# A change to a kernel

A Trainium2 kernel in Tile. Each change is traced through the code before it is run; then its result is given, and at the end why.

## The inputs

From the reference program:

~~~python
D_MODEL = 1024
BATCH = 1
SEQ = 512
DEPTH = 2
GRID_W = 64
CTX_LEN = 256
CONV_DIM = 512
CONV_K = 31
ML_HEADS = 4
ML_HEAD_DIM = 128
ML_DIM = ML_HEADS * ML_HEAD_DIM
ML_CHUNK = 128
MLA_HEADS = 8
QK_NOPE = 64
QK_ROPE = 32
V_HEAD = 64
Q_LORA = 768
KV_LORA = 256
ROPE_THETA = 10000.0
ROPE_FREQ = QK_ROPE // 4
MLA_SCALE = (QK_NOPE + QK_ROPE) ** -0.5
Q_BLOCK = 128
D_FF = 4 * D_MODEL
N_BRANCH = 3
LN_EPS = 1e-5
COLS = (2 * CONV_DIM, 3 * ML_DIM, ML_DIM, 4 * ML_HEADS, Q_LORA, KV_LORA, QK_ROPE, N_BRANCH * D_MODEL)
IN_SPLITS = tuple(int(s) for s in np.cumsum(COLS)[:-1])
N_IN = int(sum(COLS))
OFF_GIF = COLS[0] + COLS[1] + COLS[2]
kernel_name = 'hybrid_conv_mlstm_mla_block'
~~~

The reference program's inputs, by name, type and shape:

~~~text
x: float32 [1, 512, 1024]
c: float32 [1, 1024]
ctx: float32 [1, 256, 1024]
c_ctx: float32 [1024]
w_mod: float32 [2, 1024, 6144]
b_mod: float32 [2, 6144]
w_in: float32 [2, 1024, 7216]
b_in: float32 [2, 7216]
w_dw: float32 [2, 31, 512]
b_dw: float32 [2, 512]
conv_norm_g: float32 [2, 512]
conv_norm_b: float32 [2, 512]
w_conv_out: float32 [2, 512, 1024]
mlstm_norm_g: float32 [2, 512]
w_mlstm_out: float32 [2, 512, 1024]
q_norm_g: float32 [2, 768]
w_uq: float32 [2, 768, 768]
kv_norm_g: float32 [2, 256]
w_ukv: float32 [2, 256, 1024]
w_mla_out: float32 [2, 512, 1024]
w_out: float32 [2, 1024, 1024]
b_out: float32 [2, 1024]
ln1_g: float32 [2, 1024]
ln1_b: float32 [2, 1024]
w1: float32 [2, 1024, 4096]
b1: float32 [2, 4096]
w2: float32 [2, 4096, 1024]
b2: float32 [2, 1024]
ln2_g: float32 [2, 1024]
ln2_b: float32 [2, 1024]
~~~

## The kernel

This version passes the check below. Parts that the changes do not touch are left out, as marked.

~~~python
import math
import numpy as np
import concourse.bass as bass
import concourse.tile as tile
from concourse import mybir
F32 = mybir.dt.float32
F32R = mybir.dt.float32r
AF = mybir.ActivationFunctionType
OP = mybir.AluOpType
AX = mybir.AxisListType
L, D, S, SC = 2, 1024, 512, 256
T = S + SC
NT = T // 128
CD, CK, FF = 512, 31, 4096
MH = 4
AH, NOPE, ROPE, QK = 8, 64, 32, 96
QL, KVL = 768, 256
GRID_W, THETA = 64, 10000.0
EPS = 1e-5
ALPHA = (2 * L) ** 0.25
KSCALE = 128.0 ** -0.5
ASCALE = QK ** -0.5
BIG = 1e30
MT_VAL, MT_GATE, MT_K, MT_Q, MT_O, MT_CQ, MT_CKV, MT_G = 0, 4, 8, 12, 16, 20, 26, 28
N_MT = 52
VG0, VG1 = 272, 288
COLS = [("b_in", N_MT), ("b_mod", 48), ("w_dw", 4 * CK), ("b_dw", 4), ("cn_g", 4), ("cn_b", 4), ("ml_g", 4),
        ("qn_g", 6), ("kvn_g", 2), ("b_out", 8), ("ln1_g", 8), ("ln1_b", 8), ("b1", 32), ("b2", 8),
        ("ln2_g", 8), ("ln2_b", 8)]
OFF, _o = {}, 0
for _n, _w in COLS:
    OFF[_n] = _o
    _o += _w
N_COLS = _o
def build(tc, I, out, dbg=None):
    nc = tc.nc
    V, A, G, PE = nc.vector, nc.scalar, nc.gpsimd, nc.tensor
    from contextlib import ExitStack
    ctx = ExitStack()
    cp = ctx.enter_context(tc.tile_pool(name="const", bufs=1))
    wp = ctx.enter_context(tc.tile_pool(name="w", bufs=3))
    gp = ctx.enter_context(tc.tile_pool(name="gen", bufs=35))
    vp = ctx.enter_context(tc.tile_pool(name="v", bufs=12))
    mp = ctx.enter_context(tc.tile_pool(name="mw", bufs=8))
    sp = ctx.enter_context(tc.tile_pool(name="small", bufs=6))
    pp = ctx.enter_context(tc.tile_pool(name="psum", bufs=1, space=bass.MemoryType.PSUM))
    dp = ctx.enter_context(tc.tile_pool(name="dram", bufs=1, space=bass.MemoryType.DRAM))
    def slot(name, dt=F32):
        return gp.tile([128, T], dt, name=name, tag="s")
    def vtile(name):
        return vp.tile([128, 4, 129], F32, name=name, tag="v")
    def wtile(name):
        return mp.tile([128, 512], F32, name=name, tag="m")
    def pg():
        return pp.tile([128, T], F32, name="pg", tag="g", bufs=2)
    def pt():
        return pp.tile([128, 512], F32, name="pt", tag="t", bufs=4)
    def load(src, n):
        t = wp.tile([128, 1152], F32, name="wr", tag="wr")
        nc.sync.dma_start(t[:, :n], src)
        return t[:, :n]
    def mload(src):
        n = src.shape[1]
        t = mp.tile([128, 512], F32, name="ml", tag="m")
        nc.sync.dma_start(t[:, :n], src)
        return t[:, :n]
    def small(n, name, bufs=6):
        return sp.tile([128, n], F32, name=name, bufs=bufs)
    cst = cp.tile([128, 640], F32, name="cst")
    ident, mask_f, mask_b = cst[:, 0:128], cst[:, 128:256], cst[:, 256:384]
    sel_f, sel_b = cst[:, 384:512], cst[:, 512:640]
    cc = cp.tile([128, 8, 2], F32, name="cc")
    nc.sync.dma_start(cc, I["cvec"])
    rope_t = cp.tile([128, 4, 2, ROPE], F32, name="rope_t")
    cols = [cp.tile([128, N_COLS], F32, name=f"cols{l}") for l in range(L)]
    ones = cp.tile([128, 1], F32, name="ones")
    G.memset(ones, 1.0)
    mhalf = cp.tile([128, 4], F32, name="mhalf")
    G.memset(mhalf, -0.5)
    def col(l, name, i):
        o = OFF[name] + i
        return cols[l][:, o:o + 1]
    def colv(l, name, n):
        return cols[l][:, OFF[name]:OFF[name] + n]
    def late_loads():
        nc.sync.dma_start(cols[1], I["cols"][1])
        nc.sync.dma_start(rope_t, I["rope"])
    sil = cp.tile([128, 8, 32], F32, name="sil")
    G.memset(sil, 0.0)
    ct = small(16, "ct", 1)
    A.activation(ct, cc.rearrange("p a b -> p (a b)"), AF.Tanh, scale=0.5)
    ch = small(16, "ch", 1)
    V.tensor_scalar(ch, cc.rearrange("p a b -> p (a b)"), 0.5, None, op0=OP.mult)
    V.scalar_tensor_tensor(sil[:, :, 0:2], ct.rearrange("p (a b) -> p a b", b=2), 1.0,
                           ch.rearrange("p (a b) -> p a b", b=2), op0=OP.add, op1=OP.mult)
    MC = [cp.tile([128, 48, 2], F32, name=f"mod{l}") for l in range(L)]
    def mod_pieces(l, r, order=((0, 1, 2, 3),)):
        for gs in order:
            ps = pt()
            for k in range(8):
                for i, g in enumerate(gs):
                    w = wtile("wm")
                    c0 = r * 2048 + g * 512
                    nc.sync.dma_start(w, I["w_mod"][l, k * 128:(k + 1) * 128, c0:c0 + 512])
                    PE.matmul(ps[32 * i:32 * i + 32, :], sil[:, k, :], w, start=(k == 0), stop=(k == 7),
                              tile_position=(0, 32 * i))
                    if i % 2:
                        yield
            ng = len(gs)
            rows = wtile("modrows")
            A.copy(rows[:32 * ng], ps[:32 * ng])
            p2 = pt()
            for t in range(4):
                PE.transpose(p2[:, t * 32 * ng:(t + 1) * 32 * ng], rows[:32 * ng, t * 128:(t + 1) * 128],
                             ident[:32 * ng, :32 * ng])
            o = OFF["b_mod"] + r * 16
            st = gs[1] - gs[0]
            gsl = slice(gs[0], gs[-1] + 1, st)
            V.tensor_tensor(MC[l][:, r * 16:(r + 1) * 16, :].rearrange("p (g t) v -> p g t v", g=4)[:, gsl],
                            p2[:, :128 * ng].rearrange("p (t g j) -> p g t j", t=4, g=ng)[:, :, :, 0:2],
                            cols[l][:, o:o + 16].rearrange("p (g t o) -> p g t o", g=4, o=1)[:, gsl]
                            .to_broadcast([128, ng, 4, 2]), op=OP.add)
    def bc2(ap):
        n = ap.shape[1]
        return ap.rearrange("p (n o) -> p n o", o=1).to_broadcast([128, n, 2])
    def pcol(name):
        return cp.tile([128, 8, 2], F32, name=name)
    def affine(l, name, g, b, sc, sh):
        p, q = pcol(name + "p"), pcol(name + "q")
        V.scalar_tensor_tensor(p, sc, 1.0, bc2(g), op0=OP.add, op1=OP.mult)
        V.scalar_tensor_tensor(q, sc, 1.0, bc2(b), op0=OP.add, op1=OP.mult)
        V.tensor_tensor(q, q, sh, op=OP.add)
        return p, q
    def plan():
        for l in range(L):
            ng = 3 if l < L - 1 else 2
            fm = lambda i, e=V: (("fm", l, i), I["w_in_fm"][l, i], 1024, e)
            k4 = lambda nm, i: ((nm, l, i), I[nm][l, i], 1024, V)
            for j in range(4):
                yield fm(MT_VAL + j)
                yield fm(MT_GATE + j)
            for i, m in enumerate((VG0, VG0, VG1, VG1)):
                yield ("w_vg", l, i), I["w_vg"][l, i, :, :4 * m], 4 * m, V
            for i in range(MT_K, MT_K + 8):
                yield fm(i)
            for i in range(MT_G, MT_G + 24):
                yield fm(i, G)
            for i in range(MT_O, MT_O + 4):
                yield fm(i, G)
            for nm in ("w_co", "w_mo"):
                for i in range(4):
                    yield k4(nm, i)
            for i in (MT_CKV, MT_CKV + 1, *range(MT_CQ, MT_CQ + 6)):
                yield fm(i)
            for i in range(2):
                yield k4("w_ukv", i)
            for i in range(4):
                yield ("w_uq", l, i), I["w_uq"][l, i], 1152, V
            for i in range(4):
                yield k4("w_ao", i)
            for _ in range(ng):
                for i in range(8):
                    yield k4("w_out", i)
            for f in range(8):
                for j in range(4):
                    yield k4("w1", 4 * f + j)
                for _ in range(ng if f == 7 else 1):
                    for i in range(4):
                        yield ("w2", l, f, i), I["w2"][l, f, i], 1024, V
    LOOK = 2
    todo, staged = plan(), []
    def ahead(k):
        while len(staged) < k:
            p = next(todo, None)
            if p is None:
                return
            staged.append((p[0], wload(*p[1:])))
    def wget(*key):
        ahead(1)
        k, w = staged.pop(0)
        assert k == key, (k, key)
        ahead(LOOK)
        return w
    def wload(src, n, eng):
        r = wp.tile([128, 1152], F32, name="wr", tag="wr")
        nc.sync.dma_start(r[:, :n], src)
        h = wp.tile([128, 1152], F32R, name="wh", tag="wh")
        lo = wp.tile([128, 1152], F32R, name="wl", tag="wl")
        A.copy(h[:, :n], r[:, :n])
        eng.tensor_sub(lo[:, :n], r[:, :n], h[:, :n])
        return h, lo
    def mm3(ps, hs, ls, xh, xl, first, last):
        PE.matmul(ps, hs, xh, start=first, stop=False)
        PE.matmul(ps, hs, xl, start=False, stop=False)
        PE.matmul(ps, ls, xh, start=False, stop=last)
    def split(name, src, n):
        h, lo = slot(name + "h", F32R), slot(name + "l", F32R)
        A.copy(h[:, :n], src)
        V.tensor_sub(lo[:, :n], src, h[:, :n])
        return h, lo
    def gemm(w, koff, nk, act, spec):
        ps = pg()
        if isinstance(spec, int):
            spec = [(0, 512, 0), (512, spec, 512)][:1 + (spec > 512)]
        for c0, c1, o in spec:
            for k in range(nk):
                a, b = (koff + k) * 128, (koff + k + 1) * 128
                mm3(ps[:, o:o + c1 - c0], w[0][:, a:b], w[1][:, a:b], act[k][0][:, c0:c1], act[k][1][:, c0:c1],
                    k == 0, k == nk - 1)
        return ps
    def ln_groups(src, nk, groups, emit, base=0):
        for tts in groups:
            ns = []
            for tt in tts:
                c0 = tt * 128 - base
                pss, st = [], small(12, "st")
                for hf in range(nk // 4):
                    ps = pt()
                    for i in range(4):
                        PE.transpose(ps[:, i * 128:(i + 1) * 128], src[hf * 4 + i][:, c0:c0 + 128], ident)
                    V.bn_stats(st[:, hf * 6:(hf + 1) * 6], ps)
                    pss.append(ps)
                mv = small(2, "mv")
                V.bn_aggr(mv, st[:, :6 * (nk // 4)])
                rs = small(2, "rs")
                V.tensor_scalar(rs[:, 0:1], mv[:, 1:2], EPS, None, op0=OP.add)
                G.tensor_tensor(rs[:, 0:1], rs[:, 0:1], mhalf[:, 0:1], op=OP.pow)
                V.scalar_tensor_tensor(rs[:, 1:2], mv[:, 0:1], -1.0, rs[:, 0:1], op0=OP.mult, op1=OP.mult)
                row = []
                for ps in pss:
                    n = wtile("ln")
                    A.activation(n, ps, AF.Identity, bias=rs[:, 1:2], scale=rs[:, 0:1])
                    row.append(n)
                ns.append(row)
            if emit is None:
                yield tts, ns
                continue
            c0, c1 = tts[0] * 128, tts[-1] * 128 + 128
            for k in range(nk):
                ps = pt()
                for i, tt in enumerate(tts):
                    PE.transpose(ps[:, i * 128:(i + 1) * 128],
                                 ns[i][k // 4][:, (k % 4) * 128:(k % 4 + 1) * 128], ident)
                emit(k, c0, c1, ps[:, :c1 - c0])
        return
    def ln_fm(src, nk, groups, emit, base=0):
        for _ in ln_groups(src, nk, groups, emit, base):
            pass
    mods = iter(())
    def pull(k):
        for _ in range(k):
            next(mods, None)
    xs_dram = dp.tile([8, 128, T], F32, name="xs_dram")
    z_dram = dp.tile([3, 8, 128, T], F32, name="z_dram")
    from itertools import chain
    GX, GC = [0, 1, 2, 3], [4, 5]
    one_sc = pcol("one_sc")
    u = []
    xin = []
    for hf in range(2):
        pieces = mod_pieces(0, 0, ((hf, 2 + hf),))
        for _ in range(8):
            next(pieces)
        if not hf:
            nc.sync.dma_start(cst, I["consts"])
            nc.sync.dma_start(cols[0], I["cols"][0])
        next(pieces, None)
        for k in range(4 * hf, 4 * hf + 4):
            t = slot("x0")
            nc.sync.dma_start(t, I["xc"][k])
            xin.append(t)
            if k < 2:
                ahead(k + 1)
        k4 = slice(4 * hf, 4 * hf + 4)
        V.tensor_scalar(one_sc[:, k4], MC[0][:, 8 + 4 * hf:12 + 4 * hf, :], 1.0, None, op0=OP.add)
        for k in range(4 * hf, 4 * hf + 4):
            x0 = xin[k]
            uf = slot("uf")
            for v, (c0, c1) in enumerate(((0, S), (S, T))):
                A.activation(uf[:, c0:c1], x0[:, c0:c1], AF.Identity, bias=MC[0][:, k, v:v + 1],
                             scale=one_sc[:, k, v:v + 1])
            u.append(split("u", uf, T))
    late_loads()
    hbin = []
    for l in range(L):
        t = cp.tile([128, N_MT], F32, name=f"hbin{l}")
        V.tensor_scalar(t, colv(l, "b_in", N_MT), 0.5, None, op0=OP.mult)
        hbin.append(t)
    kb, bg = [], []
    for l in range(L):
        t = cp.tile([128, 4], F32, name=f"kb{l}")
        V.tensor_scalar(t, colv(l, "b_in", N_MT)[:, MT_K:MT_K + 4], KSCALE, None, op0=OP.mult)
        kb.append(t)
        t = cp.tile([128, 8], F32, name=f"bg{l}")
        V.tensor_tensor(t, colv(l, "b_in", N_MT)[:, MT_CQ:MT_CQ + 8], colv(l, "qn_g", 8), op=OP.mult)
        bg.append(t)
    hcn = []
    for l in range(L):
        t = cp.tile([128, 8], F32, name=f"hcn{l}")
        V.tensor_scalar(t, colv(l, "cn_g", 8), 0.5, None, op0=OP.mult)
        hcn.append(t)
    for l in range(L):
        full = l < L - 1
        n = T if full else S
        groups = [GX, GC] if full else [GX]
        qts = sum(groups, [])
        segs = [(0, S), (S, T)] if full else [(0, S)]
        tg_ = [([0, 1], 0, 0, 256), ([2, 3], 0, 256, 512)] + ([(GC, 1, S, T)] if full else [])
        split_spec = [(a, b, a) for _, _, a, b in tg_]
        if l == 0:
            mods = chain(mod_pieces(0, 1), mod_pieces(0, 2))
        B = lambda i: col(l, "b_in", i)
        HB = lambda i: hbin[l][:, i:i + 1]
        resid = I["xc"] if l == 0 else xs_dram
        def win(i, cols_n):
            return gemm(wget("fm", l, i), 0, 8, u, cols_n)
        bvg = cp.tile([128, VG0 + VG1], F32, name=f"bvg{l}", tag="bvg")
        nc.sync.dma_start(bvg, I["b_vg"][l:l + 1, :].to_broadcast([128, VG0 + VG1]))
        hc, ca = [], []
        for j in range(4):
            ps = win(MT_VAL + j, n)
            val = slot("val")
            A.activation(val[:, :n], ps[:, :n], AF.Identity, bias=HB(MT_VAL + j), scale=0.5)
            ps = win(MT_GATE + j, n)
            tg = slot("tg")
            A.activation(tg[:, :n], ps[:, :n], AF.Tanh, bias=HB(MT_GATE + j), scale=0.5)
            h = slot("hc")
            V.scalar_tensor_tensor(h[:, :n], tg[:, :n], 1.0, val[:, :n], op0=OP.add, op1=OP.mult)
            hc.append(h)
            pull(4)
        def conv_taps():
            for j in range(4):
                acc = slot("ca")
                ca.append(acc)
                wd = lambda t: col(l, "w_dw", j * CK + t)
                h = hc[j]
                V.tensor_scalar(acc[:, :n], h[:, :n], wd(15), col(l, "b_dw", j), op0=OP.mult, op1=OP.add)
                for d in [x for i in range(1, 16) for x in (-i, i)]:
                    for s0, s1 in ((0, S), (S, n)):
                        if s1 <= s0:
                            continue
                        a, b = max(s0, s0 - d), min(s1, s1 - d)
                        V.scalar_tensor_tensor(acc[:, a:b], h[:, a + d:b + d], wd(15 + d), acc[:, a:b],
                                               op0=OP.mult, op1=OP.add)
                    yield
        taps = conv_taps()
        def some_taps(k):
            for _ in range(k):
                next(taps, None)
        vt = []
        for tt in range(NT):
            t = vtile("vt")
            G.memset(t[:, :, 128:129], 1.0)
            vt.append(t)
        gt = slot("gt").rearrange("p (t j) -> p t j", t=NT)
        G.memset(gt, 0.0)
        kr = cp.tile([128, NT, ROPE], F32, name=f"kr{l}", tag="kr")
        for hf, w_n in ((0, VG0), (1, VG1)):
            ws = [wget("w_vg", l, hf * 2 + q) for q in range(2)]
            for tt in range(NT):
                ps = pg()
                t0 = tt * 128
                for k in range(8):
# ... lines 364 to 366 left out
                    o = ps[:, :w_n]
                    PE.matmul(o, uh[:, t0:t0 + 128], wh[:, a:b], start=(k == 0), stop=False)
                    PE.matmul(o, uh[:, t0:t0 + 128], wl[:, a:b], start=False, stop=False)
                    PE.matmul(o, ul[:, t0:t0 + 128], wh[:, a:b], start=False, stop=(k == 7))
                bo = hf * VG0
                V.tensor_tensor(vt[tt][:, 2 * hf:2 * hf + 2, 0:128], ps[:, 0:256].rearrange("p (h d) -> p h d", h=2),
                                bvg[:, bo:bo + 256].rearrange("p (h d) -> p h d", h=2), op=OP.add)
                if hf == 0:
                    V.tensor_tensor(gt[:, tt, :].rearrange("p (g j) -> p g j", g=4)[:, :, 0:4],
                                    ps[:, 256:272].rearrange("p (g j) -> p g j", g=4),
                                    bvg[:, 256:272].rearrange("p (g j) -> p g j", g=4), op=OP.add)
                else:
                    V.tensor_tensor(kr[:, tt, :], ps[:, 256:288], bvg[:, VG0 + 256:VG0 + 288], op=OP.add)
        R = slot("rows")
        for tts in ([0, 1, 2, 3], [4, 5]):
            ps = pt()
            for i, tt in enumerate(tts):
                PE.transpose(ps[:, i * 128:(i + 1) * 128], gt[:, tt, :], ident)
            c0, c1 = tts[0] * 128, tts[-1] * 128 + 128
            A.copy(R[:, c0:c1], ps[:, :c1 - c0])
        r36 = slice(0, 36)
        li, fr = R[r36], R[64:100]
# ... lines 389 to 391 left out
        A.activation(ab, ab, AF.Exp, scale=-1.0)
        ln = slot("lnr")[r36]
        A.activation(ln, ab, AF.Ln, bias=1.0)
        nd = slot("ndr")[r36]
        V.tensor_scalar(nd, ab, 1.0, None, op0=OP.add)
        V.scalar_tensor_tensor(nd, nd, 1.0, ab, op0=OP.subtract, op1=OP.subtract)
        V.tensor_scalar(lf, fr, 0.0, None, op0=OP.min)
        V.tensor_sub(lf, lf, ln)
        V.tensor_tensor(lf, lf, nd, op=OP.add)
# ... lines 401 to 403 left out
        for tt in range(NT):
            a, b = tt * 128, tt * 128 + 128
            V.tensor_tensor_scan(bc[0:4, a:b], lf[0:4, a:b], zero[0:4, a:b], 0.0, op0=OP.add, op1=OP.add)
            rv = slice(b - 1, a - 1 if a else None, -1)
            V.tensor_tensor_scan(bc[32:36, rv], lf[32:36, rv], zero[32:36, rv], 0.0, op0=OP.add, op1=OP.add)
        m = ln
# ... lines 410 to 412 left out
        V.tensor_tensor_scan(m[32:36, ::-1], lf[32:36, ::-1], li[32:36, ::-1], 0.0, op0=OP.add, op1=OP.max)
        mprev = small(NT, "mprev", 1)[r36]
        V.memset(mprev, 0.0)
        V.tensor_copy(mprev[0:4, 5:6], m[0:4, 639:640])
# ... lines 417 to 421 left out
        M_ = bc
        V.tensor_sub(M_, m, bc)
        mlast = small(NT, "mlast", 1)[r36]
        V.memset(mlast, 0.0)
        V.tensor_copy(mlast[0:4, :], M_[0:4, 127:768:128])
        V.tensor_copy(mlast[32:36, :], M_[32:36, 0:768:128])
        def chunks(ap):
            return ap.rearrange("p (t j) -> p t j", t=NT)
        def cbc(ap):
            return ap.rearrange("p (t o) -> p t o", o=1).to_broadcast([36, NT, 128])
        A_ = lf
        V.tensor_tensor(chunks(A_), cbc(mprev), chunks(M_), op=OP.subtract)
        A.activation(A_, A_, AF.Exp)
        W_ = zero
        V.tensor_tensor(chunks(W_), chunks(g_), cbc(mlast), op=OP.subtract)
        A.activation(W_, W_, AF.Exp)
        E_ = m
        A.activation(E_, m, AF.Exp, scale=-1.0)
        kinds = {}
        for name, src in (("g", g_), ("M", M_), ("A", A_), ("W", W_), ("E", E_)):
            ps = pt()
            for tt in range(NT):
                PE.transpose(ps[:, tt * 36:(tt + 1) * 36], src[:, tt * 128:(tt + 1) * 128], ident[r36, r36])
            c = cp.tile([128, NT, 2, 4], F32, name=f"col{name}{l}", tag=f"col{name}")
            pv = ps[:, :NT * 36].rearrange("p (t j) -> p t j", t=NT)
            for d in range(2):
                A.copy(c[:, :, d, :], pv[:, :, 32 * d:32 * d + 4])
            kinds[name] = c
        ast = cp.tile([128, 2, NT, 4], F32, name=f"ast{l}", tag="ast")
        for d, sel in ((0, sel_f), (1, sel_b)):
            ps = pt()
            PE.matmul(ps[:, :NT * 4], sel, kinds["A"][:, :, d, :], start=True, stop=True)
            V.tensor_copy(ast[:, d].rearrange("p t h -> p (t h)"), ps[:, :NT * 4])
        kT, qT = [], []
        for h in range(MH):
            ps = win(MT_K + h, T)
            t = slot("kT")
            A.activation(t, ps, AF.Identity, bias=kb[l][:, h:h + 1], scale=KSCALE)
            kT.append(t)
            pull(2)
        for h in range(MH):
            ps = win(MT_Q + h, n)
            t = slot("qT")
            A.activation(t[:, :n], ps[:, :n], AF.Identity, bias=B(MT_Q + h))
            qT.append(t)
            pull(2)
        pull(99)
        cst_ = [cp.tile([128, 4, 129], F32, name=f"cs{l}{d}", tag=f"cs{d}") for d in range(2)]
# ... lines 470 to 472 left out
        def mstep(j, d):
            tt = order[d][j]
            c0, c1 = tt * 128, tt * 128 + 128
            if tt in qts:
                ps = pt()
                for h in range(MH):
                    PE.transpose(ps[:, h * 128:(h + 1) * 128],
                                 kinds["M"][:, tt, d, h:h + 1].to_broadcast([128, 128]), ident)
                dm = wtile("dm")
                msk = (mask_f, mask_b)[d]
                V.tensor_tensor(dm.rearrange("p (h s) -> p h s", h=4), ps.rearrange("p (h s) -> p h s", h=4),
                                msk[:, None, :].to_broadcast([128, 4, 128]), op=OP.add)
                for h in range(MH):
                    A.activation(dm[:, h * 128:(h + 1) * 128], dm[:, h * 128:(h + 1) * 128], AF.Exp,
                                 bias=kinds["g"][:, tt, d, h:h + 1], scale=-1.0)
                ps = pt()
                for h in range(MH):
                    PE.matmul(ps[:, h * 128:(h + 1) * 128], kT[h][:, c0:c1], qT[h][:, c0:c1], start=True, stop=True)
                P = wtile("P")
                V.tensor_tensor(P, dm, ps, op=OP.mult)
                ndt = mp.tile([128, 4, 129], F32, name="ndt", tag="m")
# ... lines 494 to 563 left out
        def gate(b, mt):
            ps = win(MT_G + b * 8 + mt, n)
            t = slot("gt_")
            A.activation(t[:, :n], ps[:, :n], AF.Tanh, bias=HB(MT_G + b * 8 + mt), scale=0.5)
            return t
        sa = []
        def conv_emit(k, c0, c1, ps):
            w_ = c1 - c0
            if c0 == 0:
                sa.append((slot("sah", F32R), slot("sal", F32R)))
            th, y = wtile("th"), wtile("y")
            A.activation(th[:, :w_], ps, AF.Tanh, bias=hcn[l][:, 4 + k:5 + k], scale=hcn[l][:, k:k + 1])
            V.tensor_scalar(y[:, :w_], ps, hcn[l][:, k:k + 1], hcn[l][:, 4 + k:5 + k], op0=OP.mult, op1=OP.add)
            V.scalar_tensor_tensor(y[:, :w_], th[:, :w_], 1.0, y[:, :w_], op0=OP.add, op1=OP.mult)
            A.copy(sa[k][0][:, c0:c1], y[:, :w_])
            V.tensor_sub(sa[k][1][:, c0:c1], y[:, :w_], sa[k][0][:, c0:c1])
# ... lines 580 to 588 left out
        for h in range(MH):
# ... lines 590 to 592 left out
            ot.append(t)
        def merge(b, wname, act):
            for mp2 in range(4):
                w = wget(wname, l, mp2)
# ... lines 597 to 618 left out
        def latent(mt0, nt, gname, nn, scale):
# ... lines 620 to 633 left out
            r = cp.tile([128, NT], F32, name=f"r{gname}{l}", tag=f"r{gname}")
# ... lines 635 to 643 left out
        def rope(x, tt, nh):
            y = sp.tile([128, nh * ROPE], F32, name="ropey", bufs=2)
            yv = y.rearrange("p (h a s f) -> p h a s f", h=nh, a=2, s=2)
            c = rope_t[:, tt, 0, :]
            s_ = rope_t[:, tt, 1, :].rearrange("p (a s f) -> p a s f", a=2, s=2)
            for s in range(2):
                for a in range(2):
                    lo = a * 16 + (1 - s) * 8
                    V.tensor_tensor(yv[:, :, a, s, :], x[:, :, lo:lo + 8],
                                    s_[:, a, s, :][:, None, :].to_broadcast([128, nh, 8]), op=OP.mult)
            V.tensor_tensor(x, x, c[:, None, :].to_broadcast([128, nh, ROPE]), op=OP.mult)
            V.tensor_tensor(x, x, y.rearrange("p (h f) -> p h f", h=nh), op=OP.add)
        def head_T(raw, tts, h, name):
            hi, lo = slot(name + "h", F32R), slot(name + "l", F32R)
            for g4 in (tts[0:4], tts[4:6]):
                if not g4:
                    continue
                ps = pt()
                for i, tt in enumerate(g4):
                    PE.transpose(ps[:QK, i * 128:(i + 1) * 128], raw[tt][:, h * QK:(h + 1) * QK], ident)
                c0, c1 = g4[0] * 128, g4[-1] * 128 + 128
                A.copy(hi[:QK, c0:c1], ps[:QK, :c1 - c0])
                V.tensor_sub(lo[:QK, c0:c1], ps[:QK, :c1 - c0], hi[:QK, c0:c1])
            return hi, lo
# ... lines 668 to 675 left out
        for hf in range(2):
            w = wget("w_ukv", l, hf)
            for tt in range(NT):
# ... lines 679 to 689 left out
                else:
                    t = vp.tile([128, 512], F32, name="va", tag="v")
                    A.activation(t, ps[:, :512], AF.Copy, scale=rkv[:, tt:tt + 1])
                    va.append(t)
        heads = {}
        def prep(pr, i, what):
            h = 2 * pr + i
            heads[what, h] = head_T(qraw, qts, h, "qh") if what == "q" else head_T(kraw, list(range(NT)), h, "kh")
        for i in range(2):
            prep(0, i, "k")
        qraw = {tt: slot("qraw") for tt in qts}
        for hf in range(2):
            ws = [wget("w_uq", l, hf * 2 + q) for q in range(2)]
            for tt in qts:
                ps = pg()
                t0 = tt * 128
                for k in range(6):
                    wh, wl = ws[k // 3]
                    a, b = (k % 3) * 384, (k % 3 + 1) * 384
                    o = ps[:, :384]
                    PE.matmul(o, cq[k][0][:, t0:t0 + 128], wh[:, a:b], start=(k == 0), stop=False)
                    PE.matmul(o, cq[k][0][:, t0:t0 + 128], wl[:, a:b], start=False, stop=False)
                    PE.matmul(o, cq[k][1][:, t0:t0 + 128], wh[:, a:b], start=False, stop=(k == 5))
                A.activation(qraw[tt][:, hf * 384:(hf + 1) * 384], ps[:, :384], AF.Copy, scale=rq[:, tt:tt + 1])
                if tt < 4:
# ... lines 715 to 722 left out
        for pr in range(AH // 2):
            bl = []
            for tts, k0, k1 in [([0, 1], 0, NT), ([2, 3], 0, NT)] + ([([4, 5], 4, NT)] if full else []):
                B_ = Block()
                B_.pr, B_.tts, B_.k0, B_.nk, B_.left, B_.pts, B_.last = pr, tts, k0, k1 - k0, 4, None, False
                bl.append(B_)
            st = [[(B_, i, qi) for i in range(2) for qi in range(2)] for B_ in bl]
            order = st[0] + ([x for p in zip(st[1], st[2]) for x in p] if full else st[1])
            steps += [(pr, x) for x in order]
        def score(x):
            B_, i, qi = x
            qh, kh = heads["q", 2 * B_.pr + i], heads["k", 2 * B_.pr + i]
            tt = B_.tts[qi]
            ps, off = (pg(), 0) if B_.k0 == 0 else (pt(), 512)
            for c0, c1 in (((0, 512), (512, T)) if B_.k0 == 0 else ((512, T),)):
                mm3(ps[:, c0 - off:c1 - off], qh[0][:QK, tt * 128:tt * 128 + 128], qh[1][:QK, tt * 128:tt * 128 + 128],
                    kh[0][:QK, c0:c1], kh[1][:QK, c0:c1], True, True)
            return ps[:, :B_.nk * 128]
        def softmax(x, sv):
            B_, i, qi = x
            if B_.pts is None:
                B_.pts = [[(mp, vp)[h].tile([128, 2, 256], F32, name="PT", tag="mv"[h]) for _ in range(B_.nk // 2)]
                          for h in range(2)]
                B_.rc = small(4, "rc")
            w_ = B_.nk * 128
            mx = small(2, "mx")
            V.reduce_max(mx[:, 0:1], sv, axis=AX.X, negate=True)
            P = slot("Pa")
            A.activation(P[:, :w_], sv, AF.Exp, bias=mx[:, 0:1], accum_out=mx[:, 1:2])
            V.reciprocal(B_.rc[:, 2 * i + qi:2 * i + qi + 1], mx[:, 1:2])
            return P
        def turn(x, P):
            B_, i, qi = x
            for k4 in range(0, B_.nk, 4):
                kk = min(4, B_.nk - k4)
                p2 = pt()
                for y in range(kk):
                    PE.transpose(p2[:, y * 128:(y + 1) * 128], P[:, (k4 + y) * 128:(k4 + y + 1) * 128], ident)
                for y in range(0, kk, 2):
                    dst = B_.pts[i][(k4 + y) // 2][:, :, qi * 128:(qi + 1) * 128]
                    src = p2[:, y * 128:(y + 2) * 128].rearrange("p (k q) -> p k q", k=2)
                    if y == 0:
                        A.copy(dst, src)
                    else:
                        V.tensor_copy(dst, src)
            B_.left -= 1
        def values(B_):
            po = pt()
            for k in range(B_.nk):
                for i in range(2):
                    h = 2 * B_.pr + i
                    PE.matmul(po[64 * i:64 * i + 64, :256], va[B_.k0 + k][:, h * 64:h * 64 + 64],
                              B_.pts[i][k // 2][:, k % 2, :], start=(k == 0), stop=(k == B_.nk - 1),
                              tile_position=(0, 64 * i))
            p3 = pt()
            for y in range(4):
                PE.transpose(p3[:, y * 128:(y + 1) * 128], B_.rc[:, y:y + 1].to_broadcast([128, 128]), ident)
            rb = wtile("rb")
            for i in range(2):
                A.copy(rb[64 * i:64 * i + 64, :256], p3[64 * i:64 * i + 64, i * 256:(i + 1) * 256])
            c0, c1 = B_.tts[0] * 128, B_.tts[-1] * 128 + 128
            V.tensor_tensor(ofs[B_.pr][:, c0:c1], po[:, :256], rb[:, :256], op=OP.mult)
        AHEAD = 2
# ... lines 786 to 790 left out
        for i, (pr, x) in enumerate(steps):
            if i % per == 0:
                ofs.append(slot("of"))
            P = softmax(x, scores.pop(i))
            if pr + 1 < AH // 2 and i % per in (1, 2, 3, 4):
                prep(pr + 1, (i % per - 1) // 2, "kq"[(i % per - 1) % 2])
            if i + AHEAD < len(steps):
# ... lines 798 to 805 left out
        oT = ofs
        oT = [split("o", t[:, :n], n) for t in oT]
        mc = MC[l]
        g1h, gb1 = pcol(f"g1h{l}"), pcol(f"gb1{l}")
        V.tensor_scalar(g1h, mc[:, 16:24, :], 0.5, None, op0=OP.mult)
        V.tensor_tensor(gb1, mc[:, 16:24, :], bc2(colv(l, "b_out", 8)), op=OP.mult)
        up, uq = affine(l, f"u2{l}", colv(l, "ln1_g", 8), colv(l, "ln1_b", 8), mc[:, 32:40, :], mc[:, 24:32, :])
        ag, ab2 = cp.tile([128, 8], F32, name=f"ag{l}"), pcol(f"ab{l}")
# ... lines 814 to 816 left out
        def packed(m):
            ts = [slot("zp", F32R) for _ in range((m + 2) // 3)]
            return [ts[i // 3][:, i % 3 * 256:(i % 3 + 1) * 256] for i in range(m)]
        zg = []
        for _, _, c0, c1 in tg_:
            if c1 - c0 == 256:
                p = packed(16)
                zg.append([(p[2 * k], p[2 * k + 1]) for k in range(8)])
            else:
                zg.append([(slot("zh", F32R)[:, :c1 - c0], slot("zlo", F32R)[:, :c1 - c0]) for k in range(8)])
        for mp2 in range(4):
            w = wget("w_ao", l, mp2)
            for i in range(2):
                mt = 2 * mp2 + i
                ps = gemm(w, 4 * i, 4, oT, n)
                for (_, _, c0, c1), zz in zip(tg_, zg):
                    g = mload(z_dram[2, mt, :, c0:c1])
                    z0 = mload(z_dram[1, mt, :, c0:c1])
                    V.scalar_tensor_tensor(g, g, 1.0, ps[:, c0:c1], op0=OP.add, op1=OP.mult)
                    V.tensor_tensor(g, g, z0, op=OP.add)
                    A.copy(zz[mt][0], g)
                    V.tensor_sub(zz[mt][1], g, zz[mt][0])
        parts = [(0, 0, S), (1, S, T)][:len(groups)]
        acc = [None] * 8
        u2 = [None] * 8
        def norm1(k, c0, c1, ps):
            v = 0 if c0 < S else 1
            if c0 == 0:
                acc[k] = slot("acc")
                u2[k] = (slot("u2h", F32R), slot("u2l", F32R))
            uf = slot("uf")
            V.tensor_scalar(uf[:, c0:c1], ps, up[:, k, v:v + 1], uq[:, k, v:v + 1], op0=OP.mult, op1=OP.add)
            A.copy(u2[k][0][:, c0:c1], uf[:, c0:c1])
            G.tensor_sub(u2[k][1][:, c0:c1], uf[:, c0:c1], u2[k][0][:, c0:c1])
            A.activation(acc[k][:, c0:c1], ps, AF.Identity, bias=ab2[:, k, v:v + 1], scale=ag[:, k:k + 1])
        for (tts, v, c0, c1), zz in zip(tg_, zg):
            w_ = c1 - c0
            if w_ == 512:
                ts_ = [vp.tile([128, 512], F32, name="t1", tag="v") for _ in range(8)]
            else:
                tp = [vp.tile([128, 512], F32, name="t1", tag="v") for _ in range(4)]
                ts_ = [tp[k // 2][:, k % 2 * 256:(k % 2 + 1) * 256] for k in range(8)]
            for mt in range(8):
                ps = gemm(wget("w_out", l, mt), 0, 8, zz, [(0, w_, 0)])
                xr = mload(resid[mt, :, c0:c1])
                A.activation(xr, xr, AF.Identity, bias=gb1[:, mt, v:v + 1], scale=ALPHA)
                V.scalar_tensor_tensor(ts_[mt], ps[:, :w_], g1h[:, mt, v:v + 1], xr, op0=OP.mult, op1=OP.add)
            ln_fm(ts_, 8, [tts], norm1, c0)
        if full:
            mods = chain(*[mod_pieces(l + 1, r) for r in range(3)])
        FB, NF = 4, 8
        for f in range(NF):
            hid = []
            for j in range(FB):
                mt = f * FB + j
                first = mt < 2
                ps = gemm(wget("w1", l, mt), 0, 8, u2, split_spec if first else n)
                r = slot("r")
                A.activation(r[:, :n], ps[:, :n], AF.Relu, bias=col(l, "b1", mt))
                pull(1)
                V.tensor_tensor(r[:, :n], r[:, :n], r[:, :n], op=OP.mult)
                hid.append(split("hid", r[:, :n], n))
            if f < NF - 1:
                for mp2 in range(4):
                    w = wget("w2", l, f, mp2)
                    for i in range(2):
                        mt = 2 * mp2 + i
                        ps = gemm(w, 4 * i, 4, hid, n)
                        for v, c0, c1 in parts:
                            V.scalar_tensor_tensor(acc[mt][:, c0:c1], ps[:, c0:c1], mc[:, 40 + mt, v:v + 1],
                                                   acc[mt][:, c0:c1], op0=OP.mult, op1=OP.add)
                    pull(1)
        pull(99)
        if full:
            nmc = MC[l + 1]
            np_, nq_ = affine(l + 1, f"u1{l}", colv(l, "ln2_g", 8), colv(l, "ln2_b", 8), nmc[:, 8:16, :], nmc[:, 0:8, :])
        def last_w2(v, c0, c1):
            for mp2 in range(4):
                w = wget("w2", l, NF - 1, mp2)
                for i in range(2):
                    mt = 2 * mp2 + i
                    ps = gemm(w, 4 * i, 4, hid, [(c0, c1, 0)])
                    V.scalar_tensor_tensor(acc[mt][:, c0:c1], ps[:, :c1 - c0], mc[:, 40 + mt, v:v + 1],
                                           acc[mt][:, c0:c1], op0=OP.mult, op1=OP.add)
        if full:
            u = [None] * 8
            def norm2(k, c0, c1, ps):
                v = 0 if c0 < S else 1
                if c0 == 0:
                    u[k] = (slot("uh", F32R), slot("ul", F32R))
                if v == 0:
                    xn = slot("xn")
                    A.activation(xn[:, c0:c1], ps, AF.Identity, bias=col(l, "ln2_b", k), scale=col(l, "ln2_g", k))
                    nc.sync.dma_start(xs_dram[k, :, c0:c1], xn[:, c0:c1])
                uf = slot("uf")
                V.tensor_scalar(uf[:, c0:c1], ps, np_[:, k, v:v + 1], nq_[:, k, v:v + 1], op0=OP.mult, op1=OP.add)
                A.copy(u[k][0][:, c0:c1], uf[:, c0:c1])
                G.tensor_sub(u[k][1][:, c0:c1], uf[:, c0:c1], u[k][0][:, c0:c1])
            for tts, v, c0, c1 in tg_:
                last_w2(v, c0, c1)
                ln_fm(acc, 8, [tts], norm2)
        else:
            gb = []
            for i in range(2):
                for hf in range(2):
                    t = slot("gb")
                    nc.sync.dma_start(t[:, :512], I["ln2_row"][i:i + 1, hf * 512:(hf + 1) * 512].to_broadcast([128, 512]))
                    gb.append(t)
            for gi, (gtt, v, c0, c1) in enumerate(tg_):
                last_w2(v, c0, c1)
                for tts, ns in ln_groups(acc, 8, [gtt], None):
                    for tt, row in zip(tts, ns):
                        for hf in range(2):
                            o = hf * 512
                            e1 = V if gi and hf == 0 else G
                            e2 = V if gi else G
                            e1.tensor_tensor(row[hf], row[hf], gb[hf][:, :512], op=OP.mult)
                            e2.tensor_tensor(row[hf], row[hf], gb[2 + hf][:, :512], op=OP.add)
                            nc.sync.dma_start(out[tt * 128:(tt + 1) * 128, o:o + 512], row[hf])
    ctx.close()
def _kmaj(w, m):
    k, mm = w.shape
    return np.ascontiguousarray(w.reshape(k // 128, 128, mm // m, m).transpose(2, 1, 0, 3)).reshape(mm // m, 128, -1)
def pack(inp):
# ... lines 941 to 943 left out
    o["cvec"] = np.ascontiguousarray(np.stack([a["c"][0], a["c_ctx"]], -1).reshape(8, 128, 2).transpose(1, 0, 2))
    o["w_mod"] = np.ascontiguousarray(a["w_mod"])
    w = a["w_in"]
    c = np.cumsum([0, 2 * CD, 3 * 512, 512, 16, QL, KVL, ROPE, 3 * D])
# ... lines 948 to 952 left out
    gcols = np.concatenate([np.arange(gi, gi + 4), np.arange(gi + 8, gi + 12),
                            np.arange(gi + 4, gi + 8), np.arange(gi + 12, gi + 16)])
    i0 = np.concatenate([np.arange(v0, v0 + 256), gcols])
    i1 = np.concatenate([np.arange(v0 + 256, v0 + 512), np.arange(c[6], c[6] + ROPE)])
    b = a["b_in"]
    o["w_in_fm"] = np.stack([_kmaj(w[l][:, fidx], 128) for l in range(L)])
    vg = np.zeros((L, 4, 128, 4 * VG1), np.float32)
    for l in range(L):
        for hf, ii in ((0, i0), (1, i1)):
            ww = w[l][:, ii].reshape(2, 4, 128, len(ii)).transpose(0, 2, 1, 3).reshape(2, 128, -1)
            vg[l, 2 * hf:2 * hf + 2, :, :ww.shape[2]] = ww
    o["w_vg"] = vg
    o["b_vg"] = np.ascontiguousarray(b[:, np.concatenate([i0, i1])])
    src = {"b_in": b[:, fidx], "b_mod": a["b_mod"], "b_dw": a["b_dw"], "cn_g": a["conv_norm_g"],
           "cn_b": a["conv_norm_b"], "ml_g": a["mlstm_norm_g"], "qn_g": a["q_norm_g"], "kvn_g": a["kv_norm_g"],
           "b_out": a["b_out"], "ln1_g": a["ln1_g"], "ln1_b": a["ln1_b"], "b1": a["b1"], "b2": a["b2"],
           "ln2_g": a["ln2_g"], "ln2_b": a["ln2_b"]}
    cols = np.zeros((L, 128, N_COLS), np.float32)
    for name, n in COLS:
        if name == "w_dw":
            v = a["w_dw"].transpose(0, 2, 1).reshape(L, 4, 128, CK).transpose(0, 2, 1, 3).reshape(L, 128, 4 * CK)
        else:
            v = src[name].reshape(L, n, 128).transpose(0, 2, 1)
        cols[:, :, OFF[name]:OFF[name] + n] = v
    o["cols"] = cols
    def k512(name):
        ww = a[name]
        return np.ascontiguousarray(ww.reshape(L, 4, 128, 4, 2, 128).transpose(0, 3, 2, 4, 1, 5)).reshape(L, 4, 128, 1024)
# ... lines 981 to 990 left out
def consts():
    i = np.arange(128)
    r = np.zeros((128, 640), np.float32)
    r[:, 0:128] = np.eye(128)
    r[:, 128:256] = np.where(i[:, None] > i[None, :], BIG, 0)
    r[:, 256:384] = np.where(i[:, None] < i[None, :], BIG, 0)
    r[127, 384:512] = 1
    r[0, 512:640] = 1
    return r
def rope_tables():
    f = np.float32
    rows = S // GRID_W
    rr, cc = np.meshgrid(np.arange(rows, dtype=f), np.arange(GRID_W, dtype=f), indexing="ij")
    inv = (f(THETA) ** (-np.arange(8, dtype=f) / f(8))).astype(f)
    ang = (np.stack([rr.reshape(-1), cc.reshape(-1)], -1)[..., None] * inv).astype(f)
    cos, sin = np.cos(ang), np.sin(ang)
    t = np.zeros((S, 2, 2, 2, 8), f)
    t[:, 0, :, 0], t[:, 0, :, 1] = cos, cos
    t[:, 1, :, 0], t[:, 1, :, 1] = -sin, sin
    return np.ascontiguousarray(t.reshape(4, 128, 2, ROPE).transpose(1, 0, 2, 3))
def kernel(**inputs):
    import concourse.bacc as bacc
    from concourse.bass_utils import run_bass_kernel_spmd
    arrays = pack(inputs)
    nc = bacc.Bacc("TRN2", target_bir_lowering=False, num_devices=1)
    aps = {k: nc.dram_tensor(k, v.shape, F32, kind="ExternalInput").ap() for k, v in arrays.items()}
    out = nc.dram_tensor("out", (S, D), F32, kind="ExternalOutput").ap()
    with tile.TileContext(nc) as tc:
        build(tc, aps, out)
    r = run_bass_kernel_spmd(nc, [arrays], core_ids=[0])
    return r.results[0]["out"].reshape(1, S, D)
~~~

## The check

Each version is built for the chip and then run in the instruction-level simulator with its race detector on. The run must end, and the outputs must be finite and agree with the reference within bounds. A version can fail by a data race, a semaphore race, a deadlock, NaN or inf, wrong values, a read of memory that it has not written, or a refusal by the build. The simulator fills memory that was never written with NaN and refuses most reads of bytes that still belong to an earlier tile. Tile gives a tile its slot at its first write; tiles of one tag take their slots in the order in which the code first writes them, while other ready work may be reordered; a deadlock over slots is found when the kernel is built. The race detector takes semaphore waits and drains, with what follows from them, as order. Queue order serves between TensorE's matmuls and transposes, except in the row-tile case below; on another engine it does not order a compute instruction's write after an earlier compute instruction's read, whatever the distance. It also counts as data races, when nothing orders them, two engines on one PSUM bank and 32-partition quadrant, reads included; two matmuls from different row tiles of one tiling mode into one bank and quadrant; and two Pool instructions in which different Q7 cores both read or both write the same 16 partitions, the cores being counted from each operand's start partition. A wait on an engine's compute instruction covers its earlier compute instructions. Most reads of SBUF or PSUM bytes last written under another tensor's name are refused, padding included.

## Change 1, to the kernel above

~~~diff
--- before.py
+++ after.py
@@ -75,6 +75,10 @@
     cols = [cp.tile([128, N_COLS], F32, name=f"cols{l}") for l in range(L)]
     ones = cp.tile([128, 1], F32, name="ones")
     G.memset(ones, 1.0)
+    pick = cp.tile([128, 2, 32], F32, name="pick")
+    G.memset(pick, 0.0)
+    for v in range(2):
+        G.memset(pick[:, v, v:v + 1], 1.0)
     mhalf = cp.tile([128, 4], F32, name="mhalf")
     G.memset(mhalf, -0.5)
     def col(l, name, i):
@@ -94,6 +98,7 @@
     V.scalar_tensor_tensor(sil[:, :, 0:2], ct.rearrange("p (a b) -> p a b", b=2), 1.0,
                            ch.rearrange("p (a b) -> p a b", b=2), op0=OP.add, op1=OP.mult)
     MC = [cp.tile([128, 48, 2], F32, name=f"mod{l}") for l in range(L)]
+    G.memset(MC[1], 0.0)
     def mod_pieces(l, r, order=((0, 1, 2, 3),)):
         for gs in order:
             ps = pt()
@@ -120,6 +125,38 @@
                             p2[:, :128 * ng].rearrange("p (t g j) -> p g t j", t=4, g=ng)[:, :, :, 0:2],
                             cols[l][:, o:o + 16].rearrange("p (g t o) -> p g t o", g=4, o=1)[:, gsl]
                             .to_broadcast([128, ng, 4, 2]), op=OP.add)
+    def mod_slow(l, r):
+        nv = 1 if (l == L - 1 and r) else 2
+        for g in range(4):
+            av = [wtile("mda") for _ in range(nv)]
+            for k in range(8):
+                w = wtile("wm")
+                c0 = r * 2048 + g * 512
+                nc.sync.dma_start(w, I["w_mod"][l, k * 128:(k + 1) * 128, c0:c0 + 512])
+                for v in range(nv):
+                    if k == 0:
+                        i_ = V.tensor_scalar(av[v], w, sil[:, k, v:v + 1], None, op0=OP.mult)
+                    else:
+                        i_ = V.scalar_tensor_tensor(av[v], w, sil[:, k, v:v + 1], av[v], op0=OP.mult, op1=OP.add)
+                    if v == 0:
+                        tc.add_manual_dep(i_.ins if hasattr(i_, 'ins') else i_, (mark[0].ins if hasattr(mark[0], 'ins') else mark[0]).name, mybir.DependencyInfo(mybir.DependencyClass.NoSync, mybir.DependencyReason.DATA))
+                if k % 2:
+                    yield
+            ps = pt()
+            for v in range(nv):
+                for t in range(4):
+                    PE.matmul(ps[32 * t:32 * t + 32, :128], pick[:, v, :], av[v][:, t * 128:(t + 1) * 128],
+                              start=(v == 0), stop=(v == nv - 1), tile_position=(0, 32 * t))
+            rows = small(128, "modrows", 1)
+            A.copy(rows, ps[:, :128])
+            p2 = pt()
+            PE.transpose(p2[:, :128], rows, ident)
+            i0 = r * 16 + 4 * g
+            o = OFF["b_mod"] + i0
+            V.tensor_tensor(MC[l][:, i0:i0 + 4, 0:nv],
+                            p2[:, :128].rearrange("p (t j) -> p t j", t=4)[:, :, 0:nv],
+                            cols[l][:, o:o + 4].rearrange("p (t o) -> p t o", o=1).to_broadcast([128, 4, nv]),
+                            op=OP.add)
     def bc2(ap):
         n = ap.shape[1]
         return ap.rearrange("p (n o) -> p n o", o=1).to_broadcast([128, n, 2])
@@ -192,12 +229,13 @@
     def mm3(ps, hs, ls, xh, xl, first, last):
         PE.matmul(ps, hs, xh, start=first, stop=False)
         PE.matmul(ps, hs, xl, start=False, stop=False)
-        PE.matmul(ps, ls, xh, start=False, stop=last)
+        return PE.matmul(ps, ls, xh, start=False, stop=last)
     def split(name, src, n):
         h, lo = slot(name + "h", F32R), slot(name + "l", F32R)
         A.copy(h[:, :n], src)
         V.tensor_sub(lo[:, :n], src, h[:, :n])
         return h, lo
+    mark = [None]
     def gemm(w, koff, nk, act, spec):
         ps = pg()
         if isinstance(spec, int):
@@ -205,7 +243,7 @@
         for c0, c1, o in spec:
             for k in range(nk):
                 a, b = (koff + k) * 128, (koff + k + 1) * 128
-                mm3(ps[:, o:o + c1 - c0], w[0][:, a:b], w[1][:, a:b], act[k][0][:, c0:c1], act[k][1][:, c0:c1],
+                mark[0] = mm3(ps[:, o:o + c1 - c0], w[0][:, a:b], w[1][:, a:b], act[k][0][:, c0:c1], act[k][1][:, c0:c1],
                     k == 0, k == nk - 1)
         return ps
     def ln_groups(src, nk, groups, emit, base=0):
@@ -308,7 +346,7 @@
         tg_ = [([0, 1], 0, 0, 256), ([2, 3], 0, 256, 512)] + ([(GC, 1, S, T)] if full else [])
         split_spec = [(a, b, a) for _, _, a, b in tg_]
         if l == 0:
-            mods = chain(mod_pieces(0, 1), mod_pieces(0, 2))
+            mods = chain(mod_slow(0, 1), mod_slow(0, 2))
         B = lambda i: col(l, "b_in", i)
         HB = lambda i: hbin[l][:, i:i + 1]
         resid = I["xc"] if l == 0 else xs_dram
@@ -863,7 +901,7 @@
                 V.scalar_tensor_tensor(ts_[mt], ps[:, :w_], g1h[:, mt, v:v + 1], xr, op0=OP.mult, op1=OP.add)
             ln_fm(ts_, 8, [tts], norm1, c0)
         if full:
-            mods = chain(*[mod_pieces(l + 1, r) for r in range(3)])
+            mods = chain(*[mod_slow(l + 1, r) for r in range(3)])
         FB, NF = 4, 8
         for f in range(NF):
             hid = []
@@ -874,8 +912,11 @@
                 r = slot("r")
                 A.activation(r[:, :n], ps[:, :n], AF.Relu, bias=col(l, "b1", mt))
                 pull(1)
+                hh, hl = slot("hidh", F32R), slot("hidl", F32R)
+                A.activation(hh[:, :n], r[:, :n], AF.Square)
                 V.tensor_tensor(r[:, :n], r[:, :n], r[:, :n], op=OP.mult)
-                hid.append(split("hid", r[:, :n], n))
+                V.tensor_sub(hl[:, :n], r[:, :n], hh[:, :n])
+                hid.append((hh, hl))
             if f < NF - 1:
                 for mp2 in range(4):
                     w = wget("w2", l, f, mp2)
~~~

### Trace

1. The hunks, in order.
- `pick` [128,2,32] in `cp`: a GpSimd memset to 0, then `pick[:, v, v:v+1]` to 1.
- `G.memset(MC[1], 0.0)`.
- New generator `mod_slow`: tag "m" tiles `mda` and `wm`, PSUM tag "t", `modrows` [128,128] in `sp`, a manual edge, writes to `MC[l]`.
- `mm3` returns its last matmul; `gemm` stores it in `mark[0]`.
- Layer 0 `mods` uses `mod_slow(0,1)`, `mod_slow(0,2)`.
- The FFN `mods` uses `mod_slow(1, r)`, r = 0..2.
- The FFN `split("hid")` is replaced by a ScalarE Square into `hh`, VectorE square of `r`, VectorE subtract into `hl`; tag "s".

2. The three memsets on `pick`. All cover partitions 0..127 from partition 0, so each Q7 core writes its own 16 partitions in every one. No two different cores meet on one partition group. All bytes are written before the first matmul reads them. `pick[:, v, :]` is a [128,32] stationary operand with ones in column v.

3. Arithmetic of `mod_slow`. `av[v][p,c]` = sum over k of `w_k[p,c] * sil[p,k,v]`; `k == 0` writes all 512 columns, so the later in-place reads see written data. `sil` is memset and then filled in columns 0:2. The matmul gives `ps[32t+j, c]` = sum over p of `pick[p,v,j] * av[v][p, 128t+c]`, so row 32t+v holds the full contraction for columns `c0+128t..`. After the transpose, `p2[p, 32t+j]` is viewed as `p t j` with t=4, j=32, and `0:nv` picks the vectors. Index check: r=1, g=0 gives `c0` = 2048, `i0` = 16, and 16*128 = 2048. r=2, g=3 gives `c0` = 5632, `i0` = 44, 44*128 = 5632; t=3 reaches index 47 of 48. The bias offset `OFF["b_mod"] + i0` follows the same index.

4. Does one `start` wipe another group's partial sum? The order is v=0: t=0..3 with `start=True`, then v=1: t=0..3 with `start=False`. The Trainium skill, "PSUM — Partial Sum Buffer", states that a first matmul clears the written-bits of its bank only on the quadrants it writes. Each t writes M=32 partitions, quadrant t alone. The v=1 matmul finds bits set on columns 0:128 and adds zero to row 0 and its sum to row 1. All eight matmuls use row position 0, so the row-tile rule is not engaged. `A.copy(rows, ps[:, :128])` reads exactly 128 partitions by 128 written columns; `p2[:, :128]` is fully written by the transpose. One engine reads each tile.

5. `nv = 1` for l=1, r=1,2: `MC[1][:, 16:48, 1]` is never computed. Readers in layer 1: `g1h` and `gb1` read `mc[:, 16:24, :]`, `affine` reads `24:40` with both v. The memset of `MC[1]` supplies finite zeros under that name. In layer 1 `tg_` and `parts` hold only v=0, and `norm1` has `c0 < S`, so the zeros reach no printed result. r=0 keeps `nv = 2`, which `np_`, `nq_` need for v=1. `ab2` is formed in left-out lines 814 to 816. For l=0, `nv = 2` fills `MC[0][:, 16:48, :]` entirely.

6. Pull counts. Each g yields at k = 1,3,5,7: 16 yields per r, equal to `mod_pieces` (2 per k, 8 k). Layer 0: four `pull(4)` take 16, eight `pull(2)` take 16, `pull(99)` runs the tail before `mc` is read. FFN: 32 + 7*4 = 60 pulls against 48 yields, and `pull(99)` precedes `affine(l + 1, ...)`.

7. The manual edge. The first pull follows `win(MT_GATE + 0)`, so `mark[0]` is a matmul, never `None`. The call is `add_manual_dep(from_inst, to_name, info)` with the new VectorE instruction as first argument and the earlier matmul's name as second. The `reason` argument is omitted; whether it is required is builder behaviour, on which the Trainium skill does not say.
Reading A: the VectorE op is ordered after the matmul. The edge points backward in trace order, like every data edge, and forms no cycle.
Reading B: the matmul is ordered after the VectorE op. In layer 0, the fourth `next` of `pull(4)` at j=0 stops at k=7 of g=0. At j=1 the first `next` runs the tail of g=0, then g=1's ops, tied to gate gemm 1. Those need the `wm` load and `mda` slots, not that gemm's PSUM. In the FFN, the ops tie to the `w1` gemm just traced and depend on the previous `av` op, tied to the previous gemm; the `r` square is traced after the pull. No data cycle appears in either reading. The edge is NoSync and removes no wait.

8. Slots of tag "m", `bufs=8`. `mod_slow` holds at most two `mda` across yields, plus `wm` tiles released after their VectorE reads. Between pulls in the conv loop and the FFN no other "m" tile is taken in the printed lines. One place holds them longer: after j=3 the generator rests at k=7 of g=3, r=1, with two `mda` live through the `w_vg` block and the gate-row section, which take only `pg`, `pt`, `slot`, `vtile`, `small` and, through `wget`, `wp` tiles where printed. The tail runs at the first `pull(2)`. By `mstep`, `pull(99)` has released both. Six free slots remain at worst.

9. PSUM tag "t", four buffers. The old generator held one `ps` across all yields; the new one takes `ps` and `p2` only inside a tail with no yield. Pressure falls.

10. Space per partition. `wp` 3 tags*3*4608 = 41472; `gp` 35*3072 = 107520; `vp` 12*2064 = 24768; `mp` 8*2064 = 16512; sum 190272 before padding. `cp` as printed: `cst` 2560, `rope_t` 1024, `cols` 2*336*4 = 2688, `sil` 1024, `MC` 768, `bvg` 2240, `kr` 768, `col*` 960, `cs` 4128, small ones about 2200, near 18400. `ropey` adds at least 1024, other `sp` tags under 1500. That is about 211000 against roughly 212992 usable by the Trainium skill, "SBUF — State Buffer". New bytes: `pick` 256 + `modrows` 512 = 768. Allocations sit in left-out lines, so the exact total cannot be formed; the printed sum leaves a narrow but positive margin.

11. FFN hunk. ScalarE runs Relu into `r`, then Square reading `r`; VectorE then overwrites `r` in place. That write after a read crosses engines on one tile, and Tile tracks it with a wait. `hh` is rounded to F32R, an output type `A.copy` already writes from this engine; `hl = r*r - hh` absorbs any difference, so `hh + hl` equals the VectorE square. The Trainium skill, "ScalarE: Activation LUTs", lists square at a 1 ULP budget. Slot use is unchanged at three per trip, `r`, `hh`, `hl`, first written in that order. `mod_slow`'s `A.copy(rows, ...)` may sit between Relu and Square and shares no tile with them.

12. Weighing. No race, unwritten read or wrong index follows from the printed lines. Remaining risks, in order of meeting: a refusal of the `add_manual_dep` call or its edge at build, then SBUF space with 768 more bytes. The riskiest new access is the read of `mc[:, 16:40, 1]` in layer 1, closed by `G.memset(MC[1], 0.0)`; next the interleaved accumulation in `ps`, closed by the output slice `ps[32 * t:32 * t + 32, :128]` giving each group its own quadrant. The version is expected to pass.

Verdict before the run: it passes the check (chance of passing: 70 in 100).

### Result

The version passed the check.

## Why change 1 passed

A near version read memory that it had not written, or went out of bounds:

~~~text
RuntimeError: Attempt to read data for sbuf tensor mod1_96 (id: 17) accessed memory that's partially uninitialized
~~~

From that version to this one (the hunks that bear on the fault; 7 others are left out):

~~~diff
--- before.py
+++ after.py
@@ -95,4 +99,5 @@
                            ch.rearrange("p (a b) -> p a b", b=2), op0=OP.add, op1=OP.mult)
     MC = [cp.tile([128, 48, 2], F32, name=f"mod{l}") for l in range(L)]
+    G.memset(MC[1], 0.0)
     def mod_pieces(l, r, order=((0, 1, 2, 3),)):
         for gs in order:
~~~

The weakest place is `nv = 1 if (l == L - 1 and r) else 2`. For layer 1 with r = 1 and 2, `mod_slow` writes only `MC[l][:, i0:i0 + 4, 0:nv]`, that is column 0, so `MC[1][:, 16:48, 1]` is never computed. Printed readers in layer 1 still take both columns: `V.tensor_scalar(g1h, mc[:, 16:24, :], 0.5, ...)`, the `gb1` line, and `affine` on `mc[:, 32:40, :]` and `mc[:, 24:32, :]`.

The rule is the check's, confirmed by the message: most reads that cover unwritten bytes are refused, even when the values are not used later. The near version lacks `G.memset(MC[1], 0.0)` and stops on "mod1_96 ... partially uninitialized"; `mod1` is `MC[1]`. The message does not name the reading instruction; it is likely the `g1h` line, the first printed reader of indices 16 and up in layer 1.

The memset writes all 48 by 2 columns under that name. In the printed lines the zeros reach only v = 1 columns of `g1h`, `gb1`, `up` and `uq` (`ab2` is formed in left-out lines), and layer 1 indexes v = 0 alone, since `tg_` and `parts` hold no context group when `full` is false. The same reader lines stand in the original kernel, where `mod_pieces` wrote `0:2` for every r. On a chip, without the memset, those unused columns would hold stale data; not run.

The trace in hindsight. Step 5 decided it: it found `MC[1][:, 16:48, 1]` uncomputed, listed the readers and closed on `G.memset(MC[1], 0.0)`.

Step 10 has a false figure: "`cols` 2*336*4 = 2688". The widths in `COLS` sum to 328, so the two tiles take 2624 bytes. Its figure "`ropey` adds at least 1024" cannot be checked from the printed lines: with `bufs=2` and `nh * ROPE` floats it is 256 bytes per head, with `nh` set in left-out lines, and 1024 corresponds to `nh` = 4.

The result settles both open doubts: the build accepts `add_manual_dep` without `reason`, and the 768 added bytes fit. It does not show which direction the edge takes.

Step 7 rested on unknown builder behaviour, and it tied the FFN ops to the `w1` gemm alone, although the `pull(1)` in the `w2` loop ties them to a `w2` gemm. Step 8's list of what the `w_vg` block and the gate-row section take omits the `cp` tiles (`kr`, the `col` tiles, `ast`), which do not use tag "m". Steps 5 (`ab2`), 8 (tag "m" use in the gate-row section) and 10 (space total) rested partly on left-out lines.

To carry over. When a change narrows what a producer writes, such as one column of two for the last layer, list every reader's slice of that tile. For most reads, a reader that still takes the full width needs those bytes written first under the same name, even if the extra values are never used.
